# A change to a kernel

A Trainium2 kernel in Tile for eight cores. Each change is traced through the code before it is run; then its result is given, and at the end why.

## The inputs

From the reference program:

~~~python
D_MODEL = 1024
BATCH = 1
SEQ = 128
DEPTH = 2
DEC_BATCH = 1
DEC_SEQ = 1024
PAST_LEN = 128
GRID_W = 64
EPS = 1e-6
D_A = 512
SHORT_K = 3
EMB_DIM = 33
FILT_ORDER = 64
DECAY_TARGET = 1e-2
FAST_DECAY_PCT = 0.3
SLOW_DECAY_PCT = 1.5
MIN_DECAY = math.log(DECAY_TARGET) / SLOW_DECAY_PCT
MAX_DECAY = math.log(DECAY_TARGET) / FAST_DECAY_PCT
N_HEADS_B = 8
Q_RANK = 256
KV_RANK = 256
NOPE_DIM = 64
ROPE_DIM = 32
V_DIM = 64
ROPE_BASE = 10000.0
D_B = N_HEADS_B * V_DIM
QK_DIM = NOPE_DIM + ROPE_DIM
ATTN_SCALE = 1.0 / math.sqrt(QK_DIM)
Q_BLOCK = 128
D_C = 1024
N_GROUPS_C = 8
G_C = D_C // N_GROUPS_C
N_EVEN = (DEPTH + 1) // 2
N_ODD = DEPTH // 2
IN_E = 4 * D_A + Q_RANK + KV_RANK + ROPE_DIM + D_B
SPLIT_E = [3 * D_A, 4 * D_A, 4 * D_A + Q_RANK, 4 * D_A + Q_RANK + KV_RANK, 4 * D_A + Q_RANK + KV_RANK + ROPE_DIM]
kernel_name = 'hybrid_hyena_mla_fnet_prefix_step'
~~~

The reference program's inputs, by name, type and shape, before any split over the cores:

~~~text
x_prompt: bfloat16 [1, 128, 1024]
x_sample: bfloat16 [1, 1024, 1024]
c: bfloat16 [1, 1024]
cache_ckv: bfloat16 [1, 1, 128, 256]
cache_krope: bfloat16 [1, 1, 128, 32]
c_ctx: bfloat16 [1024]
norm_g: bfloat16 [2, 1024]
w_mod: bfloat16 [2, 1024, 3072]
b_mod: bfloat16 [2, 3072]
w_in_e: bfloat16 [1, 1024, 3104]
conv_w: bfloat16 [1, 3, 1536]
conv_b: bfloat16 [1, 1536]
filt_w1: bfloat16 [1, 33, 64]
filt_b1: bfloat16 [1, 64]
filt_w2: bfloat16 [1, 64, 64]
filt_b2: bfloat16 [1, 64]
filt_w3: bfloat16 [1, 64, 1024]
hyena_skip: bfloat16 [1, 512]
q_norm_g: bfloat16 [1, 256]
kv_norm_g: bfloat16 [1, 256]
w_uq: bfloat16 [1, 256, 768]
w_ukv: bfloat16 [1, 256, 1024]
w_out_e: bfloat16 [1, 1024, 1024]
w_in_o: bfloat16 [1, 1024, 2048]
fnet_w: bfloat16 [1, 8, 128, 128]
w_out_o: bfloat16 [1, 1024, 1024]
final_g: bfloat16 [1024]
~~~

## The kernel

This version passes the check below. Parts that the changes do not touch are left out, as marked.

~~~python
import math
import numpy as np
from concourse import mybir
import concourse.bass as bass
BF = mybir.dt.bfloat16
FH = mybir.dt.float16
F32 = mybir.dt.float32
ALU = mybir.AluOpType
ACT = mybir.ActivationFunctionType
AX = mybir.AxisListType
GROUPS = [list(range(8))]
EPS = 1e-6
SCALE = 1.0 / math.sqrt(96.0)
TWO_PI = 2.0 * math.pi
MESH = ("core_a", "core_b", "hbm")
def input_shard_spec():
    return {
        "x_sample": (None, MESH, None),
        "x_prompt": (None, MESH, None),
        "w_mod": (None, None, MESH),
        "b_mod": (None, MESH),
        "w_uq": (None, None, MESH),
        "w_ukv": (None, None, MESH),
        "fnet_w": (None, MESH, None, None),
    }
def perm128():
    p = np.arange(128)
    return 2 * (p % 64) + p // 64
def perm1024():
    return (128 * np.arange(8)[:, None] + perm128()[None, :]).reshape(-1)
def const_tables():
    t = {}
    pm = perm1024()
    pp = perm128()
    s = np.arange(1024, dtype=np.float64)
    ang = np.pi * np.outer(2 * s + 1, 2 * s + 1) / 4096.0
    ang = ang[np.ix_(pm, pm)]
    c = np.cos(ang).reshape(8, 128, 1024).transpose(1, 0, 2)
    t["dct"] = c.reshape(128, 8 * 1024).astype(np.float16)
    l = pm[:512].astype(np.float64)
    ke = 2 * np.arange(512.0)
    k = np.concatenate([ke, ke + 1])
    ang = 2 * np.pi * np.outer(l, k) / 1024.0
    fc = (np.cos(ang) / 32.0).reshape(4, 128, 1024).transpose(1, 0, 2)
    fs = (np.sin(ang) / 32.0).reshape(4, 128, 1024).transpose(1, 0, 2)
    t["fseq"] = np.stack([fc, fs], axis=1).reshape(128, 2 * 4 * 1024).astype(np.float16)
    cols = []
    off = {}
    def put(name, arr):
        arr = np.asarray(arr, dtype=np.float64)
        full = np.zeros((128, arr.shape[1]))
        full[: arr.shape[0]] = arr
        off[name] = (sum(a.shape[1] for a in cols), arr.shape[1])
        cols.append(full)
    t["ident"] = np.eye(128).astype(np.float16)
    n = np.arange(128.0)
    a128 = np.pi * np.outer(2 * n + 1, 2 * n + 1) / 512.0
    put("c128", np.cos(a128))
    put("s128", np.sin(a128))
    g = 2 * np.pi * np.outer(n, n) / 128.0
    put("pc", np.cos(g) / math.sqrt(128.0))
    put("ps", np.sin(g) / math.sqrt(128.0))
    put("gc", 0.5 * np.cos(g) / math.sqrt(128.0))
    put("gs", -0.5 * np.sin(g) / math.sqrt(128.0))
    w = np.pi * (2 * pm + 1) / 2048.0
    put("rc", (np.cos(w / 2) / 32.0).reshape(8, 128).T)
    sig = np.where(np.arange(128) < 64, 1.0, -1.0)[:, None]
    put("rs", sig * (np.sin(w / 2) / 32.0).reshape(8, 128).T)
    w = np.pi * (2 * n + 1) / 256.0
    put("rcp", (np.cos(w / 2) / 32.0).reshape(128, 1))
    put("rsp", (np.sin(w / 2) / 32.0).reshape(128, 1))
    pos = np.arange(1024)
    row, col = pos // 64, pos % 64
    inv = 10000.0 ** (-np.arange(0, 16, 2) / 16.0)
    angr = np.stack([row[:, None] * inv, col[:, None] * inv], axis=1)
    cosf = np.repeat(np.cos(angr)[:, :, None, :], 2, axis=2).reshape(1024, 32)
    sg = np.array([-1.0, 1.0])[None, None, :, None]
    sinf = (np.repeat(np.sin(angr)[:, :, None, :], 2, axis=2) * sg).reshape(1024, 32)
    tab = np.full((128, 1024), SCALE)
    tab[64:96] = SCALE * cosf[pm].T
    tab[96:128] = SCALE * sinf[pm].T
    t["rope"] = tab.astype(np.float16)
    t["blob"] = np.concatenate(cols, axis=1).astype(np.float16)
    t["off"] = off
    zs = []
    for L in (1024, 128):
        tt = np.linspace(0.0, 1.0, L)[:, None]
        ww = 2.0 * math.pi * np.arange(L)[:, None] / L
        f = np.linspace(1e-4, 15, 16)[None, :]
        zs.append(np.concatenate([tt, np.cos(f * ww), -np.sin(f * ww)], axis=1).T)
    t["z"] = np.concatenate(zs, axis=1).astype(np.float16)
    mind = math.log(1e-2) / 1.5
    maxd = math.log(1e-2) / 0.3
    deltas = np.abs(np.linspace(mind, maxd, 512))
    core = np.zeros((8, 128, 8 * 128 + 128 + 64))
    for r in range(8):
        d = deltas[64 * r : 64 * r + 64]
        for L, base, nb, order in ((1024, 0, 8, pm), (128, 1024, 1, n.astype(int))):
            tt = np.linspace(0.0, 1.0, L)
            fw = np.exp(-tt[:, None] * d)
            bw = np.zeros_like(fw)
            bw[:-1] = fw[1:]
            both = np.concatenate([fw, bw], axis=1)[order]
            core[r, :, base : base + nb * 128] = (
                both.reshape(nb, 128, 128).transpose(1, 0, 2).reshape(128, nb * 128)
            )
        own = 128 * r + pp
        core[r, :, 1152:1184] = cosf[own]
        core[r, :, 1184:1216] = sinf[own]
    t["core"] = core.astype(np.float16)
    return t
def kernel(tc, ins, outs):
    nc = tc.nc
    ins = {k: v[tuple(slice(None) for _ in v.shape)] for k, v in ins.items()}
    T = const_tables()
    off = T["off"]
    d_dct = nc.inline_tensor(T["dct"], name="k_dct")
    d_fseq = nc.inline_tensor(T["fseq"], name="k_fseq")
    d_blob = nc.inline_tensor(T["blob"], name="k_blob")
    d_ident = nc.inline_tensor(T["ident"], name="k_ident")
    d_rope = nc.inline_tensor(T["rope"], name="k_rope")
    d_z = nc.inline_tensor(T["z"], name="k_z")
    d_core = nc.inline_tensor(T["core"], name="k_core")
    pid_s = nc.sync.partition_id()
    with tc.tile_pool(name="sb", bufs=1) as sb, tc.tile_pool(
        name="ps", bufs=2, space=bass.MemoryType.PSUM
    ) as pp:
        def psB(shape, dt=F32, name="pB"):
            return pp.tile(shape, dt, name=name, tag="B", bufs=4)
        def psM(shape, dt=F32, name="pM"):
            return pp.tile(shape, dt, name=name, tag="M", bufs=4)
        CHAINS = (
            "woe oall", "dct opall", "xall0 woo0", "xall1 woo1", "wlat fseq0", "lall fseq1",
            "wmod0 mall1", "mall0 x_e", "wmod1 x_o", "farg0 farg1 on", "turn0 turn1 dft_k fo_p", "latTp onesf",
            "xT vx xa", "xh_s0 qT payu", "xh_p0 va payg", "hown sg gotu", "junk xg gotg", "z uA yT",
            "h1f uB wr yT1", "hd x1c sv xf", "habs thg ya thg1", "core x0c yRo", "vxT fo_s",
            "eo sq_e sq_o", "xs vxr t1_ks t1_s", "xp t2_ks t2_s", "hp0 ue", "cm_ks yRe", "cm_s sg1",
            "h2 dft_v PQ", "wz od", "lats latp dg1", "t1_kp t1_p", "t2_kp t2_p",
        )
        TAGS = {n: f"c{i}" for i, c in enumerate(CHAINS) for n in c.split()}
        def st(shape, dt, name, bufs=None):
            kw = {}
            if name in TAGS:
                kw["tag"] = TAGS[name]
            if bufs:
                kw["bufs"] = bufs
            return sb.tile(shape, dt, name=name, **kw)
        mm = nc.tensor.matmul
        V = nc.vector
        S = nc.scalar
        P = nc.gpsimd
        def after(one, anchor, sync=True):
            tc.add_manual_dep(
                one.ins, anchor.ins.name,
                mybir.DependencyInfo(
                    mybir.DependencyClass.Sync if sync else mybir.DependencyClass.NoSync,
                    mybir.DependencyReason.DATA,
                ),
                reason="order",
            )
            return one
        with tc.manual_schedule():
            wz = st([128, 512], FH, "wz")
            V.memset(wz[:], 0.0)
            dmy = st([128, 1], F32, "dmy")
            V.memset(dmy[:], 0.0)
            vecs = st([16, 128], BF, "vecs")
            vecn = st([24, 128], BF, "vecn")
            ident_t = st([128, 128], FH, "ident")
            xs = st([128, 1024], BF, "xs")
            xp = st([16, 1024], BF, "xp")
            wmod0 = st([128, 8, 384], BF, "wmod0")
            wmod1 = st([128, 8, 384], BF, "wmod1")
            bmod = st([2, 2, 384], BF, "bmod")
            z = st([33, 1152], FH, "z")
            fw1 = st([33, 64], BF, "fw1")
            fw2 = st([64, 64], BF, "fw2")
            fb = st([64, 2], BF, "fb")
            wm = st([128, 8, 320], BF, "wm")
            SY = nc.sync.dma_start
            wmv = ins["w_mod"].rearrange("l (k p) n -> l p k n", p=128)
            win = ins["w_in_e"][0].rearrange("(k p) n -> p k n", p=128)
            def load_wm(i):
                c0 = (512, 0, 1024, 1536, 2592)[i]
                return SY(out=wm[:, :, 64 * i : 64 * i + 64], in_=win[:, :, bass.ds(pid_s * 64 + c0, 64)])
            P.dma_start(out=ident_t[:], in_=d_ident[:, :])
            P.dma_start(out=vecs[8:16, :], in_=ins["c_ctx"].rearrange("(k p) -> k p", p=128))
            P.dma_start(out=z[:], in_=d_z[:, :])
            P.dma_start(out=fw1[:], in_=ins["filt_w1"][0])
            P.dma_start(out=fb[:, 0:1], in_=ins["filt_b1"][0].unsqueeze(1))
            P.dma_start(out=fb[:, 1:2], in_=ins["filt_b2"][0].unsqueeze(1))
            P.dma_start(out=fw2[:], in_=ins["filt_w2"][0])
            ident = ident_t[:]
            for par in range(2):
                SY(
                    out=xs[64 * par : 64 * par + 64, :],
                    in_=ins["x_sample"][0].rearrange("(j t) d -> t j d", t=2)[par],
                )
            S.activation(dmy[:], dmy[:], ACT.Tanh)
            nc.scalar.dma_start(out=vecs[0:8, :], in_=ins["c"][0].rearrange("(k p) -> k p", p=128))
            nc.scalar.dma_start(out=xp[:], in_=ins["x_prompt"][0])
            for h in range(2):
                SY(out=wmod0[:, 4 * h : 4 * h + 4], in_=wmv[0][:, 4 * h : 4 * h + 4])
            SY(out=bmod[:], in_=ins["b_mod"].partition_broadcast(2))
            for i in range(3):
                load_wm(i)
            SY(out=vecn[0:16, :], in_=ins["norm_g"].rearrange("l (k p) -> (l k) p", p=128))
            SY(out=vecn[16:24, :], in_=ins["final_g"].rearrange("(k p) -> k p", p=128))
            onesb = st([128, 128], BF, "onesb")
            V.memset(onesb[:], 1.0)
            mhalf = st([128, 2], F32, "mhalf")
            V.memset(mhalf[:], -0.5)
            epst = st([128, 1], F32, "epst")
            V.memset(epst[:], EPS)
            ones = st([128, 1], FH, "ones")
            V.memset(ones[:], 1.0)
            vb = st([16, 128], BF, "vb")
            V.memset(vb[:], 0.0)
            ckr = st([128, 128], BF, "ckr")
            V.memset(ckr[:], 0.0)
            SIN_S = TWO_PI * (1.0 - 1e-6)
            junk = st([128, 1024], BF, "junk")
            def rstd_from(ss, parts, n, tag):
                r = st([128, n], F32, f"rs_{tag}")
                e = st([128, n], F32, f"re_{tag}")
                P.tensor_tensor(out=e[0:parts], in0=ss, in1=epst[0:parts, 0:1].broadcast_to((parts, n)), op=ALU.add)
                P.tensor_tensor(out=r[0:parts], in0=e[0:parts], in1=mhalf[0:parts, 0:n], op=ALU.pow)
                return r
            def mean_sq(dst, parts, src, n):
                S.activation(junk[0:parts, 0:n], src, ACT.Square, scale=1.0 / math.sqrt(n), accum_out=dst)
            def exchange(pairs, stream):
                with tc.collective(
                    replica_groups=GROUPS, shared_outs=[d for d, *_ in pairs], sems=len(pairs), stream=stream
                ) as cc:
                    incs = [
                        cc.remote_dma_broadcast_einops(d, s_, remote_sem=cc.sems[i], **{how: pat})
                        for i, (d, s_, how, pat) in enumerate(pairs)
                    ]
                    for i, (d, *_) in enumerate(pairs):
                        cc.wait_inc(cc.sems[i], incs[i], acquire=[d])
            def warm(n, cols=512, src=None):
                pw = psM([128, 512])
                for i in range(n):
                    mm(pw[:, 0:cols], lhsT=wz[:, 0:128], rhs=wz[:, 0:cols] if src is None else src, start=True, stop=True)
            ALLG = "R p f -> S p R f"
            warm(8)
            xT = st([128, 8, 144], FH, "xT")
            ss_s = st([128, 1], F32, "ss_s0")
            mean_sq(ss_s[:], 128, xs[:], 1024)
            rs_s = rstd_from(ss_s[:], 128, 1, "s0")
            identb = st([128, 128], BF, "identb")
            V.tensor_copy(identb[:], ident)
            pv = psB([128, 16], BF)
            nc.tensor.transpose(pv[:], vecs[:], identb[0:16, 0:16])
            vT0 = st([128, 16], F32, "vT0")
            V.tensor_copy(vT0[:], pv[:])
            th0 = st([128, 16], F32, "th0")
            S.activation(th0[:], vT0[:], ACT.Tanh, scale=0.5)
            ss_p = st([128, 1], F32, "ss_p0")
            mean_sq(ss_p[0:16], 16, xp[:], 1024)
            rs_p = rstd_from(ss_p[0:16], 16, 1, "p0")
            warm(4)
            sc2 = st([128, 16], F32, "sc2")
            V.scalar_tensor_tensor(out=sc2[:], in0=th0[:], scalar=1.0, in1=vT0[:], op0=ALU.add, op1=ALU.mult)
            silc = st([128, 8, 2], FH, "silc")
            V.tensor_scalar(
                out=silc[:], in0=sc2[:].rearrange("p (c k) -> p k c", c=2), scalar1=0.5, scalar2=None, op0=ALU.mult
            )
            xh_s = st([128, 1024], FH, "xh_s0")
            V.tensor_scalar(out=xh_s[:], in0=xs[:], scalar1=rs_s[:], scalar2=None, op0=ALU.mult)
            pt = psB([128, 8, 128], FH)
            for k in range(8):
                nc.tensor.transpose(pt[:, k], xh_s[:, 128 * k : 128 * k + 128], ident)
            fbf = st([64, 2], F32, "fbf")
            V.tensor_scalar(out=fbf[:], in0=fb[:], scalar1=1.0 / TWO_PI, scalar2=None, op0=ALU.mult)
            chunks = ((0, 512), (512, 512), (1024, 128))
            h1f = st([64, 1152], FH, "h1f")
            h2 = st([64, 2, 1152], FH, "h2")
            def filt_mm(layer, w_, src):
                arg = st([64, 1153], F32, f"farg{layer}")
                P.memset(arg[:, 1152:1153], 0.0)
                for i, (c0, n) in enumerate(chunks):
                    pf = psM([64, 512])
                    mm(pf[:, 0:n], lhsT=w_[:], rhs=src[:, c0 : c0 + n], start=True, stop=True)
                    if i == 1 and layer == 0:
                        V.tensor_scalar(
                            out=arg[:, c0 : c0 + n], in0=pf[:, 0:n], scalar1=1.0 / TWO_PI,
                            scalar2=fbf[:, layer : layer + 1], op0=ALU.mult, op1=ALU.add,
                        )
                    else:
                        S.activation(
                            arg[:, c0 : c0 + n], pf[:, 0:n], ACT.Identity, scale=1.0 / TWO_PI, bias=fbf[:, layer : layer + 1]
                        )
                return arg
            def filt_turn(layer, arg):
                turn = st([64, 1152], F32, f"turn{layer}")
                V.tensor_scalar(
                    out=turn[:], in0=arg[:, 0:1152], scalar1=12582912.0, scalar2=12582912.0, op0=ALU.add, op1=ALU.subtract
                )
                V.tensor_tensor(out=arg[:, 0:1152], in0=arg[:, 0:1152], in1=turn[:], op=ALU.subtract)
            for h in range(2):
                V.tensor_copy(xT[:, 4 * h : 4 * h + 4, 0:128], pt[:, 4 * h : 4 * h + 4])
            xh_p = st([128, 1024], FH, "xh_p0")
            V.tensor_scalar(out=xh_p[0:16, :], in0=xp[:], scalar1=rs_p[0:16], scalar2=None, op0=ALU.mult)
            def mod_row(l, wmod):
                pm_ = psB([2, 384])
                for k in range(8):
                    mm(pm_[:], lhsT=silc[:, k], rhs=wmod[:, k], start=(k == 0), stop=(k == 7))
                mrow = st([2, 384], FH, f"mrow{l}")
                V.tensor_tensor(out=mrow[:], in0=pm_[:], in1=bmod[:, l], op=ALU.add)
                return mrow
            mrow0 = mod_row(0, wmod0)
            pt2 = psB([128, 8, 16], FH)
            for k in range(8):
                nc.tensor.transpose(pt2[:, k], xh_p[0:16, 128 * k : 128 * k + 128], ident[0:16, 0:16])
            V.tensor_copy(xT[:, :, 128:144], pt2[:])
            xall = [st([128, 8, 4, 144], FH, f"xall{h}") for h in range(2)]
            mall0 = st([2, 8, 384], FH, "mall0")
            gx = [
                (xall[h][:].rearrange("p r k t -> p r (k t)"), xT[:, 4 * h : 4 * h + 4].rearrange("p k t -> p (k t)"),
                 "repeat", ALLG)
                for h in range(2)
            ]
            exchange([(mall0[:], mrow0[:], "repeat", ALLG)] + gx, "x")
            arg = filt_mm(0, fw1, z)
            filt_turn(0, arg)
            S.activation(dmy[:], dmy[:], ACT.Sin)
            S.activation(h1f[:], arg[:, 0:1152], ACT.Sin, scale=SIN_S)
            pvn = psB([128, 24], BF)
            nc.tensor.transpose(pvn[:], vecn[:], identb[0:24, 0:24])
            vT = st([128, 24], F32, "vT")
            V.tensor_copy(vT[:], pvn[:])
            anti = st([128, 128], FH, "anti")
            P.tensor_copy(anti[:], ident[:, ::-1])
            xTr = st([128, 8, 144], BF, "xTr")
            ptr = psB([128, 8, 128], BF)
            for k in range(8):
                nc.tensor.transpose(ptr[:, k], xs[:, 128 * k : 128 * k + 128], identb[:])
            ptr2 = psB([128, 8, 16], BF)
            for k in range(8):
                nc.tensor.transpose(ptr2[:, k], xp[0:16, 128 * k : 128 * k + 128], identb[0:16, 0:16])
            def mcols(l, mall):
                pc = psB([128, 24, 2])
                for j in range(24):
                    mm(
                        pc[:, j], lhsT=mall[:, j // 3, (j % 3) * 128 : (j % 3) * 128 + 128], rhs=ident[0:2, 0:2],
                        start=True, stop=True,
                    )
                return pc
            def mcols2(l, pc):
                a = st([128, 2, 8], F32, f"ada_a{l}")
                sg_ = st([128, 2, 2, 8], F32, f"ada_s{l}")
                for c in range(2):
                    V.scalar_tensor_tensor(
                        out=a[:, c], in0=pc[:, 8:16, c], scalar=1.0, in1=vT[:, 8 * l : 8 * l + 8],
                        op0=ALU.add, op1=ALU.mult,
                    )
                    a_m = V.tensor_copy(sg_[:, 0, c], pc[:, 0:8, c])
                for c in range(2):
                    V.tensor_copy(sg_[:, 1, c], pc[:, 16:24, c])
                return a, sg_[:, 0], sg_[:, 1], a_m
            pc0 = mcols(0, mall0)
            warm(6)
            arg = filt_mm(1, fw2, h1f)
            warm(6)
            a0, s0, gt0, a_m = mcols2(0, pc0)
            hown = st([128, 8, 128], FH, "hown")
            for k in range(8):
                if k % 2 == 0:
                    V.tensor_scalar(
                        out=hown[:, k], in0=xT[:, k, 0:128], scalar1=a0[:, 0, k : k + 1], scalar2=s0[:, 0, k : k + 1],
# ... lines 372 to 397 left out
            def load_dct(q):
                SY(out=dct[:, 2 * q : 2 * q + 2].rearrange("p b c -> p (b c)"), in_=d_dct[:, 2048 * q : 2048 * q + 2048])
# ... lines 400 to 414 left out
            def cst(name):
                o, n = off[name]
                return blob[:, o : o + n]
            def filt_sin():
                for d in range(2):
                    S.activation(
                        h2[:, d, 0:1024].rearrange("p (b t j) -> p b t j", b=8, t=2),
                        arg[:, d : d + 1024].rearrange("p (b j t) -> p b t j", b=8, t=2),
                        ACT.Sin, scale=SIN_S,
                    )
                    S.activation(h2[:, d, 1024:1152], arg[:, 1024 + d : 1152 + d], ACT.Sin, scale=SIN_S)
            hp0 = st([128, 8, 128], FH, "hp0")
            def filt_turn1():
                V.tensor_scalar(
                    out=turn1[:], in0=arg[:, 0:1152], scalar1=12582912.0, scalar2=12582912.0, op0=ALU.add, op1=ALU.subtract
                )
# ... lines 431 to 458 left out
            def proj_mm(c0, m, h, ps=None):
                n = 512 if h < 2 else 128
                pS = (ps or psB)([128, 512])
                for k in range(8):
                    rhs = xall[k // 4][:, 4 * h : 4 * h + 4, k % 4, 0:128] if h < 2 else hp0[:, k]
                    mm(pS[0:m, 0:n], lhsT=wm[:, k, c0 : c0 + m], rhs=rhs, start=(k == 0), stop=(k == 7))
                    if k == 3 and h < 2:
                        yield pS
                yield pS
            def run(g):
                r = None
                for r in g:
                    pass
                return r
# ... lines 473 to 478 left out
            def evac_u(u, m, ps_, h):
                if h < 2:
                    return S.copy(
                        u[0:m, 1 + 512 * h : 513 + 512 * h].rearrange("p (s j t) -> p s t j", s=4, t=2),
                        ps_[0:m].rearrange("p (s t j) -> p s t j", s=4, t=2),
                    )
                return S.copy(u[0:m, 1027:1155], ps_[0:m, 0:128])
            def lat_mm(hsrc):
                pl = psB([128, 512])
                pr_ = psB([128, 32])
                for k in range(8):
                    mm(pl[:], lhsT=hsrc(k), rhs=wlat[:, k, 0:512], start=(k == 0), stop=(k == 7))
                    mm(pr_[:], lhsT=hsrc(k), rhs=wlat[:, k, 512:544], start=(k == 0), stop=(k == 7))
                return pl, pr_
            def lat_norm(pl, tag):
                ss = st([128, 2], F32, f"ss_{tag}")
                for i in range(2):
                    mean_sq(ss[:, i : i + 1], 128, pl[:, 256 * i : 256 * i + 256], 256)
                r = rstd_from(ss[:], 128, 2, f"l{tag}")
                lat = st([128, 640], FH, f"lat{tag}")
                V.memset(lat[:, 512:640], 0.0)
                return r, lat
            def lat_scale(pl, r, lat):
                for i, g in enumerate((qg, kvg)):
                    V.scalar_tensor_tensor(
                        out=lat[:, 256 * i : 256 * i + 256], in0=pl[:, 256 * i : 256 * i + 256], scalar=r[:, i : i + 1],
                        in1=g[:], op0=ALU.mult, op1=ALU.mult,
                    )
            def lat_T(lat):
                pt = psB([128, 5, 128], FH)
                for i in range(5):
                    nc.tensor.transpose(pt[:, i], lat[:, 128 * i : 128 * i + 128], ident)
                return pt
# ... lines 512 to 519 left out
            for h in range(3):
                ps_ = run(proj_mm(0, 128, h, psM))
                a_u = evac_u(uA, 128, ps_, h)
                a_first = a_first or a_u
            pl, kr32 = lat_mm(lambda k: hown[:, k])
            r_l, lat_s = lat_norm(pl, "s")
            rsw = st([128, 32], F32, "rsw")
            halves = lambda ap: ap.rearrange("p (a h n) -> p a h n", a=2, h=2)
            for h in range(2):
                V.tensor_copy(halves(rsw[:])[:, :, h], halves(kr32[:])[:, :, 1 - h])
# ... lines 530 to 556 left out
            lall = st([128, 8, 5, 128], FH, "lall")
            exchange(
                [(lall[:].rearrange("p r k t -> p r (k t)"), latT[:].rearrange("p k t -> p (k t)"), "repeat", ALLG)], "l"
            )
            for i in range(6):
# ... lines 562 to 580 left out
            def conv(u, m, d0, h):
                pS = (psB if u is uA else psM)([128, 512])
                n = 512 if h < 2 else 128
                for t in range(3):
                    if h < 2:
                        rhs = u[0:m, 512 * h + t : 512 * h + t + 512].rearrange("p (s j t) -> p s t j", s=4, t=2)
                    else:
                        rhs = u[0:m, 1026 + t : 1154 + t]
                    mm(pS[0:m, 0:n], lhsT=diag[0:m, d0 + t, 0:m], rhs=rhs, start=(t == 0), stop=(t == 2))
                return pS
# ... lines 591 to 593 left out
            for h in range(3):
# ... lines 595 to 602 left out
                )
            plp, krp = lat_mm(lambda k: hp0[:, k])
            r_p, lat_p = lat_norm(plp, "p")
            S.activation(dmy[:], dmy[:], ACT.Exp)
# ... lines 607 to 611 left out
            def vx_T():
                pvt = psB([128, 8, 2, 64], FH)
                for b in range(8):
                    nc.tensor.transpose(pvt[:, b, 0], vx[:, 128 * b : 128 * b + 128], ident[0:64, 0:64])
                for b in range(8):
                    nc.tensor.transpose(pvt[:, b, 1], vxr[:, 128 * b : 128 * b + 128], ident[0:64, 0:64])
                pvtp = psB([128, 64], FH)
                nc.tensor.transpose(pvtp[:], vx[:, 1024:1152], ident[0:64, 0:64])
                S.copy(vxT[:, 0:8], pvt[:])
                for d in range(2):
                    S.copy(vxT[:, 8, d], pvtp[:])
# ... lines 623 to 625 left out
            def lat_p_scale():
                V.tensor_copy(lat_p[:, 512 + 64 : 512 + 96], krp[:])
                lat_scale(plp, r_p, lat_p)
                V.tensor_copy(stk[:], krp[:])
                V.scalar_tensor_tensor(
                    out=stc[:], in0=plp[:, 256:512], scalar=r_p[:, 1:2], in1=kvg[:], op0=ALU.mult, op1=ALU.mult
                )
            h0 = st([64, 4], F32, "h0")
            def norms():
                for i, (b0, b1, c0) in enumerate(((0, 8, 0), (8, 9, 1024))):
                    pn = psB([64, 2])
                    nb = (b1 - b0) * 2
# ... lines 638 to 650 left out
                V.tensor_scalar(out=rn[:, 1:2], in0=rn[:, 1:2], scalar1=32.0 / 128.0, scalar2=None, op0=ALU.mult)
            def dft(src, o):
                for h in range(2):
                    po = psB([128, 4, 128])
                    for f in range(4 * h, 4 * h + 4):
                        for s_ in range(8):
                            mm(
                                po[:, f - 4 * h], lhsT=dct[:, s_, 128 * f : 128 * f + 128], rhs=src(s_),
                                start=(s_ == 0), stop=(s_ == 7),
                            )
# ... lines 661 to 663 left out
                    yield
            def dft_p(src, o):
                po = psB([128, 2, 64])
                mm(po[:, 0], lhsT=cst("c128"), rhs=src[:, 0], start=True, stop=True)
                mm(po[:, 1], lhsT=cst("s128"), rhs=src[:, 1], start=True, stop=True)
                S.copy(o[:, 0], po[:])
            def cmul(eng, o, k0, k1, nb, tag, sign):
                t1 = st([128, nb, 2, 64], FH, f"t1_{tag}")
                t2 = st([128, nb, 2, 64], FH, f"t2_{tag}")
                r = st([128, nb, 2, 64], FH, f"cm_{tag}")
                for d in range(2):
                    eng.tensor_tensor(out=t1[:, :, d], in0=o[:, :, d], in1=k0, op=ALU.mult)
                    eng.tensor_tensor(out=t2[:, :, d], in0=o[:, :, 1 - d], in1=k1, op=ALU.mult)
                    eng.tensor_tensor(
                        out=r[:, :, d], in0=t1[:, :, d], in1=t2[:, :, d],
                        op=ALU.add if (sign > 0) == (d == 0) else ALU.subtract,
                    )
                return r
            bc = lambda nm, nb: cst(nm).unsqueeze(2).broadcast_to((128, nb, 64))
            dk = st([128, 8, 2, 64], FH, "dft_k")
            dkp = st([128, 1, 2, 64], FH, "dftp_k")
            dv = st([128, 8, 2, 64], FH, "dft_v")
            dvp = st([128, 1, 2, 64], FH, "dftp_v")
            g_dk = dft(lambda s_: eo[:, s_].rearrange("p d c -> p (d c)"), dk)
            g_dv = dft(lambda s_: vxT[:, s_].rearrange("p d c -> p (d c)"), dv)
            V.tensor_copy(kT[64:96, 0:128], ccT[64:96, 2])
            qT = st([128, 1152], FH, "qT")
# ... lines 691 to 726 left out
            def values():
                for t0 in (0, 5):
                    pvv = psB([128, 5, 64])
                    for t in range(t0, t0 + 5):
                        for i in range(2):
                            lhs = ccT[:, i] if t == 0 else (lall[:, t - 1, 2 + i] if t < 9 else latTp[:, 2 + i])
                            mm(pvv[:, t - t0], lhsT=lhs, rhs=wukv[:, i, 64:128], start=(i == 0), stop=(i == 1))
                    S.copy(va[:, t0 : t0 + 5, 0:64], pvv[:])
                    yield
# ... lines 736 to 738 left out
            def neg_max(g0, g1):
                m1 = st([128, 4], F32, f"m1_{g0}")
                n = g1 - g0
                V.reduce_max(m1[:, 0:n], mx[:, g0:g1], axis=AX.X)
                V.tensor_scalar(out=nm[:, g0:g1], in0=m1[:, 0:n], scalar1=-1.0, scalar2=None, op0=ALU.mult)
            def max_row(g0, g1):
                n = g1 - g0
                pmr = psB([128, 4, 128])
                for i in range(n):
                    mm(pmr[96:97, i], lhsT=nm[:, g0 + i : g0 + i + 1], rhs=ident, start=True, stop=True, tile_position=(0, 96))
                S.copy(qT[96:97, 128 * g0 : 128 * g1].rearrange("p (a b) -> p a b", b=128), pmr[96:97, 0:n])
# ... lines 750 to 771 left out
            def gates():
                thg = st([128, 1152], FH, "thg")
                for h in range(3):
                    t0, n = 512 * h, 512 if h < 2 else 128
                    for ps_ in proj_mm(192, 128, h):
                        yield
                    c = slice(t0, t0 + n)
                    S.activation(thg[:, c], ps_[:, 0:n], ACT.Tanh, scale=0.5)
                    V.scalar_tensor_tensor(out=sg[:, c], in0=thg[:, c], scalar=1.0, in1=ps_[:, 0:n], op0=ALU.add, op1=ALU.mult)
                    yield
# ... lines 782 to 784 left out
            def attend(h):
# ... lines 786 to 790 left out
                def pv_(j, kt, pe):
                    for q in range(nq):
                        mm(
                            po[:, q], lhsT=pe[:, 128 * q : 128 * q + 128], rhs=va[:, kt],
                            start=(j == 0 and q == 0), stop=(j == len(kts) - 1 and q == nq - 1),
                        )
                for j, kt in enumerate(kts):
                    pst = psM([128, 512])
                    mm(pst[:, 0:qn], lhsT=kT[:, 128 * kt : 128 * kt + 128], rhs=qT[0:97, q0 : q0 + qn], start=True, stop=True)
                    pe = st([128, 512], FH, "pexp", bufs=3)
                    S.activation(pe[:, 0:qn], pst[:, 0:qn], ACT.Exp)
                    pend.append((j, kt, pe))
                    if len(pend) > 2:
                        pv_(*pend.pop(0))
                    yield
# ... lines 806 to 831 left out
            def weave(a, b, na=1, nb=1):
                done = object()
                while True:
                    for _ in range(na):
                        if next(a, done) is done:
                            return
                    for _ in range(nb):
                        next(b, None)
            def chain(*gs):
                for g in gs:
                    yield from g
            def chain_pairs(*gs):
                while True:
                    for g in gs:
                        next(g, None)
                    yield
            def step(f, *a):
                f(*a)
                yield
# ... lines 851 to 874 left out
            def hyena_prompt():
                pyp = psB([128, 128])
                mm(pyp[0:64], lhsT=yvp[:, 0, 0], rhs=cst("c128"), start=True, stop=False)
                mm(pyp[0:64], lhsT=yvp[:, 0, 1], rhs=cst("s128"), start=False, stop=True)
                V.scalar_tensor_tensor(
                    out=ya[:, 1024:1152], in0=pyp[0:64], scalar=rn[:, 1:2], in1=sv[:, 1024:1152], op0=ALU.mult, op1=ALU.add
                )
                V.tensor_tensor(
                    out=yT[0:64, :, 128:144], in0=ya[:, 1024:1152].rearrange("p (r t) -> p r t", r=8),
                    in1=xg[:, 1024:1152].rearrange("p (r t) -> p r t", r=8), op=ALU.mult,
                )
            lat_p_scale()
            pqk = prompt_qk()
            def dk_and_prompt():
                for i, _ in enumerate(g_dk):
                    yield
                    if i in (0, 2, 4):
                        next(pqk, None)
            fill0 = chain(step(vx_T), dk_and_prompt())
            weave(maxima(0, 4), fill0)
            run(fill0)
            dft_p(eo[:, 8], dkp)
            kf = cmul(P, dk, bc("rc", 8), bc("rs", 8), 8, "ks", 1)
            kfp = cmul(P, dkp, bc("rcp", 1), bc("rsp", 1), 1, "kp", 1)
            after(load_wm(3), a_q0)
            load_wm(4)
            woe = st([128, 8, 1024], BF, "woe")
            for h in range(2):
                SY(
                    out=woe[64 * h : 64 * h + 64],
                    in_=ins["w_out_e"][0, 512 * h : 512 * h + 512].rearrange("(s p) n -> p s n", p=64),
                )
            SY(out=wmod1[:], in_=wmv[1])
            wino = ins["w_in_o"][0].rearrange("(k p) n -> p k n", p=128)
            wio = []
            for i, wname in enumerate(("wu", "wg")):
                w_ = st([128, 8, 1024], BF, wname)
                for h in range(2):
                    SY(out=w_[:, 4 * h : 4 * h + 4], in_=wino[:, 4 * h : 4 * h + 4, 1024 * i : 1024 * i + 1024])
                wio.append(w_)
            fnw = st([128, 128], BF, "fnw")
            SY(out=fnw[:], in_=ins["fnet_w"][0, 0])
            fseq = [st([128, 4, 1024], FH, "fseq0")]
            SY(out=fseq[0][:].rearrange("p b c -> p (b c)"), in_=d_fseq[:, 0:4096])
            run(pqk)
            SY(out=outs[2][0, 0], in_=stc[:])
            SY(out=outs[3][0, 0], in_=stk[:])
            fill = chain(g_dv, step(dft_p, vxT[:, 8], dvp), norms(), gates())
            vals = values()
            next(vals, None)
            max_row(0, 4)
            next(fill, None)
            next(vals, None)
            weave(maxima(8, 9), fill)
            next(fill, None)
            att0 = chain(attend(0), attend(2))
            weave(maxima(4, 8), chain_pairs(att0, fill))
            max_row(8, 9)
            max_row(4, 8)
            xg = st([64, 1152], FH, "xg")
            wr = st([64, 1024], FH, "wr")
            ya = st([64, 1152], FH, "ya")
            yv = cmul(V, dv, kf[:, :, 0], kf[:, :, 1], 8, "s", -1)
            yvp = cmul(V, dvp, kfp[:, :, 0], kfp[:, :, 1], 1, "p", -1)
            weave(fill, att0)
            run(att0)
            att1 = attend(1)
            for _ in range(2):
                next(att1, None)
            mrow1 = mod_row(1, wmod1)
            V.tensor_tensor(out=xg[:], in0=x0c[:], in1=sg[0:64, :], op=ALU.mult)
            attend2(0)
            attend2(2)
            hyena_prompt()
            weave(inverse(yv), att1)
            run(att1)
            attend2(1)
            mall1 = st([2, 8, 384], FH, "mall1")
            exchange([(mall1[:], mrow1[:], "repeat", ALLG)], "m")
            fseq.append(st([128, 4, 1024], FH, "fseq1"))
            SY(out=fseq[1][:].rearrange("p b c -> p (b c)"), in_=d_fseq[:, 4096:8192])
            woo = [st([128, 4, 1024], BF, f"woo{h}") for h in range(2)]
            woov = ins["w_out_o"][0].rearrange("(k p) n -> p k n", p=128)
            for h in range(2):
                SY(out=woo[h][:], in_=woov[:, 4 * h : 4 * h + 4])
            def late_small():
                pc1 = mcols(1, mall1)
                pab = psB([128, 2, 128])
                mm(pab[:, 0], lhsT=cst("gc"), rhs=fnw[:], start=True, stop=True)
                mm(pab[:, 1], lhsT=cst("gs"), rhs=fnw[:], start=True, stop=True)
                AB = st([128, 2, 128], FH, "AB")
                r = mcols2(1, pc1)
                V.tensor_copy(AB[:], pab[:])
                return r, AB
            def out_proj(y_t, w_t, gates_, res, tag, scaled, meantime):
                yR = st([128, 8, 144], FH, f"yR{tag}")
                x_ = st([128, 8, 144], F32, f"x_{tag}")
                sq = st([128, 8, 144], BF, f"sq_{tag}")
                exchange([(yR[:], y_t[:], "rearrange", "R p S f -> S p R f")], "y" + tag)
                meantime()
                for f0 in (0, 3, 6):
                    n = min(3, 8 - f0)
                    po = psB([128, 3, 144])
                    for i in range(n):
                        f = f0 + i
                        for s_ in range(8):
                            mm(po[:, i], lhsT=w_t(s_, f), rhs=yR[:, s_], start=(s_ == 0), stop=(s_ == 7))
                    for i in range(n):
                        f = f0 + i
                        for c, sl in ((0, slice(0, 128)), (1, slice(128, 144))):
                            V.scalar_tensor_tensor(
                                out=x_[:, f, sl], in0=po[:, i, sl], scalar=gates_[:, c, f : f + 1], in1=res[:, f, sl],
                                op0=ALU.mult, op1=ALU.add,
                            )
                        scaled(x_, f)
                    S.activation(sq[:, f0 : f0 + n], x_[:, f0 : f0 + n], ACT.Square, scale=1.0 / 32.0)
                return x_, sq
            xa = st([128, 8, 146], FH, "xa")
            L1 = {}
            def between():
                (L1["a"], L1["s"], L1["g"], _), L1["AB"] = late_small()
                V.tensor_copy(xa[:, :, 144:146], L1["s"].rearrange("p c k -> p k c"))
            def scaled1(x_, f):
                for c, sl in ((0, slice(0, 128)), (1, slice(128, 144))):
                    if f % 2:
                        S.mul(xa[:, f, sl], x_[:, f, sl], L1["a"][:, c, f : f + 1])
                    else:
                        P.tensor_scalar(out=xa[:, f, sl], in0=x_[:, f, sl], scalar1=L1["a"][:, c, f : f + 1], scalar2=None, op0=ALU.mult)
            x1, sq1 = out_proj(yT, lambda s_, f: woe[:, s_, 128 * f : 128 * f + 128], gt0, xTr, "e", scaled1, between)
            rr1 = st([128, 2], F32, "rr1")
            V.memset(rr1[:], 1.0)
            pmc = psB([128, 2])
            for lo, n, c in ((0, 128, 0), (128, 16, 1)):
                for f in range(8):
                    mm(pmc[0:n, c : c + 1], lhsT=sq1[:, f, lo : lo + n], rhs=onesb[:, 0:1], start=(f == 0), stop=(f == 7))
                V.tensor_copy(rr1[0:n, c : c + 1], pmc[0:n, c : c + 1])
            rs1 = rstd_from(rr1[:], 128, 2, "x1")
            dg1 = st([128, 144], F32, "dg1")
            V.tensor_scalar(out=dg1[:, 0:128], in0=ident, scalar1=rs1[:, 0:1], scalar2=None, op0=ALU.mult)
            V.tensor_scalar(out=dg1[:, 128:144], in0=ident[:, 0:16], scalar1=rs1[:, 1:2], scalar2=None, op0=ALU.mult)
            onesf = st([128, 128], F32, "onesf")
            P.memset(onesf[:], 1.0)
            pms = psB([128, 144])
            mm(pms[:], lhsT=onesf[:], rhs=dg1[:], start=True, stop=True)
            rst = st([128, 146], F32, "rst")
            V.memset(rst[:, 144:146], 1.0)
            V.tensor_copy(rst[:, 0:144], pms[:])
            recv = []
            for i, nm in enumerate(("u", "g")):
                pay = st([128, 8, 146], FH, f"pay{nm}")
                got = st([128, 8, 146], FH, f"got{nm}")
                for f0 in (0, 3, 6):
                    n = min(3, 8 - f0)
                    po = psB([128, 3, 146])
                    for j in range(n):
                        f = f0 + j
                        for k in range(8):
                            mm(po[:, j], lhsT=wio[i][:, k, 128 * f : 128 * f + 128], rhs=xa[:, k], start=(k == 0), stop=(k == 7))
                    V.tensor_tensor(
                        out=pay[:, f0 : f0 + n], in0=po[:, 0:n], in1=rst[:].unsqueeze(1).broadcast_to((128, n, 146)), op=ALU.mult
                    )
                exchange([(got[:], pay[:], "rearrange", "R p S f -> S p R f")], nm)
                recv.append(got)
            uR, gR = recv
            negi = st([128, 128], FH, "negi")
            V.tensor_scalar(out=negi[:], in0=ident, scalar1=-1.0, scalar2=None, op0=ALU.mult)
            ue = st([128, 2, 4, 128], FH, "ue")
            for par in range(2):
                pu = psB([128, 4, 128])
                for j in range(4):
                    mm(pu[:, j], lhsT=uR[:, j, 0:128], rhs=ident, start=True, stop=False)
                    mm(pu[:, j], lhsT=uR[:, j + 4, 0:128], rhs=ident if par == 0 else negi[:], start=False, stop=True)
                (S.copy if par else V.tensor_copy)(ue[:, par], pu[:])
            upT = st([128, 128], FH, "upT")
            P.tensor_copy(upT[:].rearrange("p (r t) -> p r t", r=8), uR[:, :, 128:144])
            pup = psB([128, 128], FH)
            nc.tensor.transpose(pup[:], upT[:], ident)
            up = st([128, 128], FH, "up")
            S.copy(up[:], pup[:])
            PQ = st([128, 2, 1152], FH, "PQ")
            for par in range(2):
                for cs in range(2):
                    po = psB([128, 512])
                    for i in range(4):
                        mm(po[:], lhsT=ue[:, par, i], rhs=fseq[cs][:, i, 512 * par : 512 * par + 512], start=(i == 0), stop=(i == 3))
                    (S.copy if cs else V.tensor_copy)(PQ[:, cs, 512 * par : 512 * par + 512], po[:])
            for cs in range(2):
                po = psB([128, 128])
                mm(po[:], lhsT=up[:], rhs=cst("pc" if cs == 0 else "ps"), start=True, stop=True)
                (S.copy if cs else V.tensor_copy)(PQ[:, cs, 1024:1152], po[:])
            for c, col, f_ in ((0, 0, 32.0), (1, 1024, math.sqrt(128.0))):
                V.scalar_tensor_tensor(
                    out=PQ[:, 0, col : col + 1], in0=uR[:, 0, 144 + c : 145 + c], scalar=f_, in1=PQ[:, 0, col : col + 1],
                    op0=ALU.mult, op1=ALU.add,
                )
            sg1 = st([128, 8, 144], FH, "sg1")
            thg1 = st([128, 8, 144], FH, "thg1")
            hb = st([128, 2], F32, "hb")
            gb = st([128, 2], F32, "gb")
            V.tensor_copy(gb[:], gR[:, 0, 144:146])
            V.tensor_scalar(out=hb[:], in0=gR[:, 0, 144:146], scalar1=0.5, scalar2=None, op0=ALU.mult)
            for c, sl in ((0, slice(0, 128)), (1, slice(128, 144))):
                S.activation(thg1[:, :, sl], gR[:, :, sl], ACT.Tanh, scale=0.5, bias=hb[:, c : c + 1])
                V.tensor_scalar(out=sg1[:, :, sl], in0=gR[:, :, sl], scalar1=gb[:, c : c + 1], scalar2=None, op0=ALU.add)
            V.scalar_tensor_tensor(out=sg1[:], in0=thg1[:], scalar=1.0, in1=sg1[:], op0=ALU.add, op1=ALU.mult)
            yT1 = st([128, 8, 144], FH, "yT1")
            for h in range(3):
                q0, qn = (512 * h, 512) if h < 2 else (1024, 128)
                po = psB([128, 512])
                for cs in range(2):
                    mm(po[:, 0:qn], lhsT=L1["AB"][:, cs], rhs=PQ[:, cs, q0 : q0 + qn], start=(cs == 0), stop=(cs == 1))
                sl = slice(64 * h, 64 * h + 64) if h < 2 else slice(128, 144)
                V.tensor_tensor(
                    out=yT1[:, :, sl], in0=po[:, 0:qn].rearrange("p (r t) -> p r t", r=8), in1=sg1[:, :, sl], op=ALU.mult
                )
            xf = st([128, 8, 144], FH, "xf")
            def scaled2(x_, f):
                if f % 2:
                    S.mul(xf[:, f], x_[:, f], vT[:, 16 + f : 17 + f])
                else:
                    P.tensor_scalar(out=xf[:, f], in0=x_[:, f], scalar1=vT[:, 16 + f : 17 + f], scalar2=None, op0=ALU.mult)
            x2, sq2 = out_proj(yT1, lambda s_, f: woo[s_ // 4][:, s_ % 4, 128 * f : 128 * f + 128], L1["g"], x1, "o", scaled2, lambda: None)
            fo = []
            for lo, n, tag in ((0, 128, "s"), (128, 16, "p")):
                po = psB([128, 8, 128], FH)
                for f in range(8):
                    nc.tensor.transpose(po[0:n, f], xf[:, f, lo : lo + n], ident)
                pr = psB([128, 1])
                for f in range(8):
                    mm(pr[0:n], lhsT=sq2[:, f, lo : lo + n], rhs=onesb[:, 0:1], start=(f == 0), stop=(f == 7))
                ss = st([128, 1], F32, f"ssf_{tag}")
                V.tensor_copy(ss[0:n], pr[0:n])
                r = rstd_from(ss[0:n], n, 1, f"f{tag}")
                o = st([128, 1024], BF, f"fo_{tag}")
                if n == 128:
                    V.tensor_scalar(out=o[:, 0:512], in0=po[:, 0:4].rearrange("p f c -> p (f c)"), scalar1=r[:], scalar2=None, op0=ALU.mult)
                    S.mul(o[:, 512:1024], po[:, 4:8].rearrange("p f c -> p (f c)"), r[:])
                else:
                    S.mul(o[0:n, :], po[0:n].rearrange("p f c -> p (f c)"), r[0:n])
                fo.append(o)
            oall = st([128, 8, 1024], BF, "oall")
            opall = st([16, 8, 1024], BF, "opall")
            exchange(
                [(oall[:], fo[0][:], "repeat", "R p f -> S p R f"), (opall[:], fo[1][0:16, :], "repeat", "R p f -> S p R f")], "o"
            )
            dst = outs[1][0].rearrange("(r j t) d -> t j r d", r=8, t=2)
            for par in range(2):
                (nc.sync if par else nc.scalar).dma_start(out=dst[par], in_=oall[64 * par : 64 * par + 64])
            nc.sync.dma_start(out=outs[0][0].rearrange("(r i) d -> i r d", r=8), in_=opall[:])
~~~

## The check

Each version is built for the chip and then run in the instruction-level simulator with its race detector on. The run must end, and the outputs must be finite and agree with the reference within bounds. A version can fail by a data race, a semaphore race, a deadlock, NaN or inf, wrong values, a read of memory that it has not written, or a refusal by the build. The simulator fills memory that was never written with NaN and refuses most reads of bytes that still belong to an earlier tile. Tile gives a tile its slot at its first write; tiles of one tag take their slots in the order in which the code first writes them, while other ready work may be reordered; a deadlock over slots is found when the kernel is built.

## Change 1, to the kernel above

~~~diff
--- before.py
+++ after.py
@@ -2,6 +2,8 @@
 import numpy as np
 from concourse import mybir
 import concourse.bass as bass
+from concourse.libnrt import PhysicalAddress
+from concourse.replica_groups import get_dma_mask_from_physical, logical_to_physical_core_id
 BF = mybir.dt.bfloat16
 FH = mybir.dt.float16
 F32 = mybir.dt.float32
@@ -238,6 +240,27 @@
                     ]
                     for i, (d, *_) in enumerate(pairs):
                         cc.wait_inc(cc.sems[i], incs[i], acquire=[d])
+            def gather_first(pairs, stream):
+                phys = lambda logical: logical_to_physical_core_id(logical, 0, trn_type="TRN2")
+                with tc.collective(
+                    replica_groups=GROUPS, shared_outs=[d[:] for d, *_ in pairs], sems=len(pairs), stream=stream
+                ) as cc:
+                    for arm in tc.SwitchCoreId([mybir.EngineType.Pool], n=128):
+                        rank = arm.logical % 8
+                        first = phys(arm.logical - rank)
+                        to = PhysicalAddress.from_phys(first, node_id=arm.pa.node_id)
+                        mask = get_dma_mask_from_physical(arm.pa.phys, first)
+                        for i, (d, src, slot) in enumerate(pairs):
+                            cc.remote_dma(
+                                slot(rank), src, remote_sem=cc.sems[i], pid=to.pnc, routing_id=to.rid,
+                                dma_engine_mask=mask,
+                            )
+                        if rank == 0:
+                            inc = sum(
+                                get_dma_mask_from_physical(phys(arm.logical + q), first).bit_count() for q in range(8)
+                            )
+                            for i, (d, *_) in enumerate(pairs):
+                                cc.wait_inc(cc.sems[i], inc, acquire=[d[:]])
             def warm(n, cols=512, src=None):
                 pw = psM([128, 512])
                 for i in range(n):
@@ -1016,9 +1039,14 @@
             P.memset(onesf[:], 1.0)
             pms = psB([128, 144])
             mm(pms[:], lhsT=onesf[:], rhs=dg1[:], start=True, stop=True)
+            oall = st([128, 8, 1024], BF, "oall")
+            opall = st([128, 1024], BF, "opall")
+            P.memset(opall[:], 0.0)
+            P.memset(oall[:, 0:2], 0.0)
             rst = st([128, 146], F32, "rst")
             V.memset(rst[:, 144:146], 1.0)
             V.tensor_copy(rst[:, 0:144], pms[:])
+            V.memset(oall[:, 2:8], 0.0)
             recv = []
             for i, nm in enumerate(("u", "g")):
                 pay = st([128, 8, 146], FH, f"pay{nm}")
@@ -1112,12 +1140,10 @@
                 else:
                     S.mul(o[0:n, :], po[0:n].rearrange("p f c -> p (f c)"), r[0:n])
                 fo.append(o)
-            oall = st([128, 8, 1024], BF, "oall")
-            opall = st([16, 8, 1024], BF, "opall")
-            exchange(
-                [(oall[:], fo[0][:], "repeat", "R p f -> S p R f"), (opall[:], fo[1][0:16, :], "repeat", "R p f -> S p R f")], "o"
+            gather_first(
+                [(oall, fo[0][:], lambda r: oall[:, r]), (opall, fo[1][0:16, :], lambda r: opall[16 * r : 16 * r + 16])], "o"
             )
             dst = outs[1][0].rearrange("(r j t) d -> t j r d", r=8, t=2)
             for par in range(2):
                 (nc.sync if par else nc.scalar).dma_start(out=dst[par], in_=oall[64 * par : 64 * par + 64])
-            nc.sync.dma_start(out=outs[0][0].rearrange("(r i) d -> i r d", r=8), in_=opall[:])
+            nc.sync.dma_start(out=outs[0][0], in_=opall[:])
~~~

### Trace

1. Hunks in order.
 - Imports: `PhysicalAddress`, `get_dma_mask_from_physical` and `logical_to_physical_core_id` are added.
 - `gather_first` is added next to `exchange`: one collective, two semaphores, a switch of 128 arms on Pool, one `remote_dma` per pair in each arm, and waits only in arms with `rank == 0`.
 - `oall` (tag of `woe`) and `opall` (tag of `dct`) are created earlier. `opall` becomes [128, 1024]. Pool zeroes `opall` and `oall[:, 0:2]`, and Vector zeroes `oall[:, 2:8]`.
 - At the end, the old tiles and the broadcast `exchange` go, and `gather_first` on stream "o" replaces them.
 - The store of `opall` loses its rearrangement.

2. Slots. Does the earlier first write of `oall` clash with `woe`? The chain is "woe oall". `woe` is read through `lambda s_, f: woe[:, s_, ...]` in `out_proj` for layer "e", whose matmuls (f0 = 0, 3, 6) are all written before `rr1`. The memsets come after `mm(pms[:], lhsT=onesf[:], rhs=dg1[:], ...)`. So `woe` is first written and last read before `oall`'s first write, and Tile makes the memset wait for those matmuls. Bytes: `woe` is 8*1024*2 = 16384 per partition, and `oall` is the same. No growth.

3. `dct opall`: `dct` serves `dft` and probably `inverse`. The body of `inverse` is left out, but `weave(inverse(yv), att1)` and `run(att1)` stand before the layer-"e" projection. `weave` ends at the exhaustion of its first argument, so all inverse work is emitted by then. `opall` needs 1024*2 = 2048 bytes against the slot's 16384, and was 16384 before. The slot's maximum is unchanged.

4. Could the earlier memsets form a cycle? Pool's neighbours are `P.memset(onesf[:], 1.0)` before and the "u" exchange and `P.tensor_copy(upT...)` after. The Pool memset of `oall` waits on TensorE matmuls whose input `yR` came from the finished "ye" exchange, and `pms` itself needs `rs1`, which Pool computed earlier. Vector's memset stands after `V.tensor_copy(rst[:, 0:144], pms[:])`. Every wait points back in program order, so there is no cycle. SBUF memsets on Pool and Vector are legal operands.

5. Are all bytes of both tiles written on a core that receives nothing? `oall[:, 0:2]` and `oall[:, 2:8]` cover slots 0 to 7; `opall[:]` covers 128 rows. On ranks 1 to 7 the final stores read zeros. That closes a read of bytes that still belong to an earlier tile there.

6. Do remote writes into rank 0 race with rank 0's own memsets? The collective declares `shared_outs=[d[:] for d, *_ in pairs]`, which names both whole tiles, as `exchange` does for its destinations. Tile's collectives have ready signals that peers wait for. The memsets precede the collective in program order and touch the same tiles, so rank 0's readiness for those tiles comes after them. Both writers, Pool and Vector, are covered because the whole tile is named.

7. Do the eight senders overlap each other? Arm rank 0 writes `oall[:, 0]` and `opall[0:16]`; rank 3 writes `oall[:, 3]` and `opall[48:64]`; rank 7 writes `oall[:, 7]` and `opall[112:128]`. These are disjoint. The sources `fo[0][:]` are [128, 1024], equal to a slot of `oall`; `fo[1][0:16, :]` is [16, 1024], equal to a slot of `opall`. All are BF, so no cast arises. Partition starts of 16r concern only DMA, and dim 0 alone steps partitions.

8. Addresses. For logical 0, rank is 0 and `first = phys(0)`. For logical 5, rank 5, `first = phys(0)`. For logical 127, rank 7, `first = phys(120)`. `to` carries that core's `pnc` and `rid`. With eight cores, the arms 0 to 7 all send to logical 0. Arms beyond that are built but not taken.

9. Semaphore value. Does the wait equal the increments? Each sender uses `mask = get_dma_mask_from_physical(arm.pa.phys, first)`. The receiver sums `get_dma_mask_from_physical(phys(arm.logical + q), first).bit_count()` for q = 0..7. If `arm.pa.phys` is `phys(arm.logical)`, each term is the same call as the sender's, including the self term q = 0. The Trainium skill states for DMA that each participating engine's last descriptor posts one strongly ordered increment after its data. A count by mask bits follows that rule if `remote_dma` posts one per masked engine. That builder's return is not printed, so the correspondence is consistent rather than proven. The full total is waited for, so no early pass from a partial sum arises, and each pair has its own semaphore: `cc.sems[0]` for `oall`, `cc.sems[1]` for `opall`.

10. Removed waits. The old exchange made every core wait for its eight arrivals. Now only rank 0 waits. Do ranks 1 to 7 need the wait? Their `oall` and `opall` receive no writes: every `remote_dma` has the target `first`. Their stores depend on local memsets, whose ordering Tile keeps. Their semaphores receive no remote increments, so nothing is left unconsumed. On rank 0, `acquire=[d[:]]` covers both tiles, so the stores on the sync and scalar queues follow the arrivals.

11. Layout of the outputs. The old prompt store mapped `opall[i, r]` to row 16r + i. The new tile holds sender r's row i at partition 16r + i, and `SY`-style `dma_start(out=outs[0][0], in_=opall[:])` writes row 16r + i. For r = 2, i = 5, both give row 37. The `oall` store is untouched, and `oall[:, r]` holds the same bytes as before with R = r.

12. Values on the other ranks. Ranks 1 to 7 now store zeros into `outs[0]` and `outs[1]`, where previously all eight stored the full result. No printed line states from which core the check takes these outputs. The explicit zero fill and the name `gather_first` show that the rank-0 result is meant to count. If other ranks were compared, the values would be finite and wrong. This remains the largest open point.

13. Weighing. Slots, coverage, layout, disjoint slices and the acquire on rank 0 all close in the code. The riskiest new access is the remote write into rank 0's zero-filled `oall`, closed by `shared_outs=[d[:] for d, *_ in pairs]` together with `cc.wait_inc(cc.sems[i], inc, acquire=[d[:]])`. Left open are the increment per masked engine and whether only the first core's outputs are compared. A pass is forecast, with wrong values from the zeroed ranks as the main alternative.

Verdict before the run: it passes the check (chance of passing: 66 in 100).

### Result

The version passed the check.

## Why change 1 passed

A near version read memory that it had not written, or went out of bounds:

~~~text
concourse.bass_interp.WorkerFailure: Worker process crashed during simulation: 2 (exit code 1), 3 (exit code 1), 4 (exit code 1), 5 (exit code 1), 6 (exit code 1), 7 (exit code 1), 8 (exit code 1)
Worker 2 raised RuntimeError: Attempt to read data for sbuf tensor oall_1936 (id: 206) accessed memory that's potentially conflicting with
- woe_874 (line 149, id: 123)
(The other workers' errors are in this exception's `raised`, and on stderr.)
~~~

From that version to this one (the hunks that bear on the fault; 3 others are left out):

~~~diff
--- before.py
+++ after.py
@@ -1040,7 +1040,12 @@
             pms = psB([128, 144])
             mm(pms[:], lhsT=onesf[:], rhs=dg1[:], start=True, stop=True)
+            oall = st([128, 8, 1024], BF, "oall")
+            opall = st([128, 1024], BF, "opall")
+            P.memset(opall[:], 0.0)
+            P.memset(oall[:, 0:2], 0.0)
             rst = st([128, 146], F32, "rst")
             V.memset(rst[:, 144:146], 1.0)
             V.tensor_copy(rst[:, 0:144], pms[:])
+            V.memset(oall[:, 2:8], 0.0)
             recv = []
             for i, nm in enumerate(("u", "g")):
@@ -1136,9 +1141,9 @@
                     S.mul(o[0:n, :], po[0:n].rearrange("p f c -> p (f c)"), r[0:n])
                 fo.append(o)
-            oall = st([128, 8, 1024], BF, "oall")
-            opall = st([16, 8, 1024], BF, "opall")
-            gather_first([(oall[:], fo[0][:]), (opall[:], fo[1][0:16, :])], "o")
+            gather_first(
+                [(oall, fo[0][:], lambda r: oall[:, r]), (opall, fo[1][0:16, :], lambda r: opall[16 * r : 16 * r + 16])], "o"
+            )
             dst = outs[1][0].rearrange("(r j t) d -> t j r d", r=8, t=2)
             for par in range(2):
                 (nc.sync if par else nc.scalar).dma_start(out=dst[par], in_=oall[64 * par : 64 * par + 64])
-            nc.sync.dma_start(out=outs[0][0].rearrange("(r i) d -> i r d", r=8), in_=opall[:])
+            nc.sync.dma_start(out=outs[0][0], in_=opall[:])
~~~

The fragile place is ranks 1 to 7. Every `cc.remote_dma` goes to `first`, so those cores receive nothing, yet all eight run the final stores from `oall` and `opall`. The old `exchange` pushed to every core, and that filled both tiles everywhere.

Tile gives a tile its slot at its first write, and `oall` shares a tag with `woe`, `opall` with `dct`. In the near version both tiles were made just before `gather_first` and nothing local wrote them, so on a core that receives nothing the store read bytes still belonging to `woe`. The message says this: workers 2 to 8 crashed, and worker 2's read of `oall` conflicts with `woe`. Worker 1 is absent from the list; likely it is rank 0, the only receiver.

This version adds `P.memset(opall[:], 0.0)`, `P.memset(oall[:, 0:2], 0.0)` and `V.memset(oall[:, 2:8], 0.0)`, which together write all of both tiles on every core, after the last matmuls on `woe`. On rank 0 the memsets precede the collective that names both tiles in `shared_outs`, the eight slices are disjoint, and `acquire=[d[:]]` puts the stores after the arrivals. The deciding rule, that a tile must be written on each core that reads it, comes from the check's text and the message.

On a chip. No chip run of this version is shown, and a pass in the simulator leaves that open.

The trace in hindsight. Step 5 decided it, with step 2 for the tag shared with `woe`. Step 10 is false in "Now only rank 0 waits": `cc.wait_inc` only announces a count, and the stores stand after the join of the arms, so on every core they wait for the largest total, the join padding the arms that announced none. Its conclusion that ranks 1 to 7 need no arrival still holds, because the join itself supplies the count there. The other recounts agree: 16384 bytes per partition for `oall` and old `opall`, 2048 for the new one, row 37 for r = 2, i = 5. The pass settles, in the simulator, the doubts of step 9 on the increment total and step 12 on zeroed ranks. Step 3 rested on the left-out body of `inverse`; step 9 on an unprinted builder.

To carry over. When a broadcast to all cores becomes a send to one, check on each core that no longer receives whether it still reads the destination tile, and which local write covers every byte of it first.
